# A change to a kernel

A Trainium2 kernel in raw Bass. Each change is traced through the code before it is run; then its result is given, and at the end why.

## The inputs

From the reference program:

~~~python
D_MODEL = 1024
BATCH = 1
SEQ = 512
DEPTH = 2
CHUNK = 64
Q_BLOCK = 128
HEAD_DIM = 64
D_MIX = D_MODEL
A_HEADS = 6
A_LEFT_CHUNKS = 8
A_REL_MAX = 128
A_NUM_REL = CHUNK + A_REL_MAX
B_HEADS = 5
IDX_HEADS = 8
IDX_DIM = 32
TOPK_MAX = 256
C_HEADS = 5
C_Q_RANK = 384
C_KV_RANK = 256
C_NOPE = 64
C_ROPE = 32
C_V = 64
D_FF = 2816
ROPE_THETA = 10000.0
EPS = 1e-6
NEG = -1e30
A_W = A_HEADS * HEAD_DIM
B_W = B_HEADS * HEAD_DIM
C_W = C_HEADS * C_V
IN_SIZES = (A_W, A_W, A_W, B_W, B_W, B_W, IDX_HEADS * IDX_DIM, IDX_DIM, IDX_HEADS,
            C_Q_RANK, C_KV_RANK, C_ROPE)
D_IN = 3 * A_W + 3 * B_W + IDX_HEADS * IDX_DIM + IDX_DIM + IDX_HEADS + C_Q_RANK + C_KV_RANK + C_ROPE
DEPTH_2 = 1
N_MEM = 256
FOX_HEADS = D_MODEL // HEAD_DIM
FOX_W = FOX_HEADS * HEAD_DIM
SB_HEADS = D_MODEL // HEAD_DIM
SB_W = SB_HEADS * HEAD_DIM
LRU_W = D_MODEL
LRU_BLOCKS = D_MODEL // HEAD_DIM
LRU_BW = LRU_W // LRU_BLOCKS
LRU_CONV = 4
LRU_C = 8.0
MEM_HEADS = 4
MEM_W = MEM_HEADS * MEM_HD
def setup_inputs(seed=0):
    out = dict(first_inputs(seed))
    for name, value in second_inputs(seed + 1).items():
        if name != "x":
            out[name + "_2"] = value
    return out
def setup_inputs(seed=0):
    import zlib
    import numpy as np
    out = dict(_drawn_inputs(seed))
    spreads = {}
    factors = {'ffn1_norm': 3.017,
     'mix_norm': 2.918,
     'a_rel_bias': 4.658,
     'c_q_norm': 8.0,
     'c_kv_norm': 8.0,
     'ffn2_norm': 3.848,
     'attn_norm_g_2': 6.161,
     'mem_norm_g_2': 8.0,
     'fox_q_norm_g_2': 8.0,
     'fox_k_norm_g_2': 8.0,
     'lru_conv_b_2': 4.781,
     'lru_b_a_2': 46.94,
     'lru_b_x_2': 40.879,
     'mem_q_norm_g_2': 8.0,
     'mem_k_norm_g_2': 8.0,
     'b_gate_2': 29.943,
     'ffn_norm_g_2': 14.202,
     'ffn_conv_b_2': 40.447}
    for name, (base, spread) in spreads.items():
        noise = np.random.default_rng([zlib.crc32(name.encode()), seed]).standard_normal(out[name].shape)
        drawn = base * np.exp(spread * noise) if base else spread * noise
        out[name] = __import__('jax').numpy.asarray(drawn.astype(out[name].dtype))
    for name, factor in factors.items():
        out[name] = (out[name] * factor).astype(out[name].dtype)
    return out
~~~

## The kernel

This version passes the check below. Parts that the changes do not touch are left out, as marked.

~~~python
from contextlib import ExitStack
import numpy as np
import concourse.bass as bass
from concourse import mybir
F32 = mybir.dt.float32
F32R = mybir.dt.float32r
ACT = mybir.ActivationFunctionType
ALU = mybir.AluOpType
P = 128
S = 512
D = 1024
KT = D // P
TT = S // P
# ... lines 14 to 17 left out
CHUNK = 64
# ... lines 19 to 23 left out
AQ, AK, AV, BQ, BK, BV, IQ, IK, IW, CQ, CKV, CKR = (
# ... lines 25 to 28 left out
(W_FINAL, W_ATTN, W_MEM, W_FFN, W_FQ, W_FK, W_MQ, W_MK, W_CW, W_CB, W_BA, W_BX, W_LAM, W_BG, W_FW, W_FB,
 W_BF) = np.cumsum([0, 8, 8, 8, 8, 1, 1, 2, 2, 32, 8, 8, 8, 8, 32, 66, 22]).tolist()
NV2 = W_BF + 1
C_ID, C_R64, C_R32, C_J, C_TRI, C_NEG1, C_CAUSAL, C_STRICT, NCON = 0, 1, 2, 3, 4, 5, 6, 7, 8
U_GU, U_DN = 2 * FT, FT
# ... lines 34 to 40 stand in the diff
U_WO = U_WOA + 3
U_FFN2 = U_WO + KT
U_LAYER = U_FFN2 + U_FFN
assert U_LAYER % RING == 0
BLOCK2 = LAYERS * U_LAYER
# ... lines 46 to 64 left out
def build(nc, A, out):
# ... lines 66 to 108 left out
    B = [nc.alloc_psum_tensor(f"bank{i}", [P, S], F32) for i in range(8)]
# ... lines 110 to 171 left out
        for _ in norm_act_parts(act, *args):
            pass
    def norm_pe(pe, *args):
        for _ in norm_pe_parts(pe, *args):
            pass
    def norm_dve(dve, *args):
        for _ in norm_dve_parts(dve, *args):
            pass
    def norm_act_parts(act, src, n, width, dim, t0, n0, ready, stat_bank, dst=None):
# ... lines 181 to 186 left out
        act.activation(RS[:, 0, 0:width // P], stat_bank[:, 0:width // P], ACT.Sqrt,
                       bias=EPSC[:, 0:1], scale=1.0 / dim).then_inc(nm_rt, 1)
# ... lines 189 to 212 left out
    def norm_dve_parts(dve, src, n, width, gain, t0, n0, bc_bank, dst=None):
# ... lines 214 to 236 left out
    def norm_pool(pool, n, t0, dst, width=S):
# ... lines 238 to 246 left out
    def normed(e, n0, k):
        e.wait_ge(nm_lo_odd if k % 2 else nm_lo_even, n0 * (KT // 2) + (k // 2 + 1))
# ... lines 249 to 258 left out
    def down_sp(sp, q, c, wd):
        def rows(qq, cc, k):
# ... lines 261 to 310 left out
        def tile(qq, cc, bank, ready=None):
# ... lines 312 to 326 left out
    def down_pe(pe, q, c, f):
        def rows(qq, cc, k, start=False, stop=False, order=range(KT)):
# ... lines 329 to 342 left out
        rows(q, c, 0, start=True, order=[4, 5, 6, 7, 0, 1, 2, 3])
# ... lines 344 to 353 left out
    QA = g("a_q", 0, [P, 3, S])
    KA = g("a_k", 6, [P, 3, S])
    VA = g("a_v", 12, [P, TT, 384])
    QB = g("b_q", 18, [P, 3, S])
    KB_ = g("b_k", 24, [P, 3, S])
    VB = g("b_v", 30, [P, TT, 328])
    IQT = g("index_q", 36, [P, 2, S])
# ... lines 361 to 366 left out
    KC = g("c_k", 70, [P, 5, S])
# ... lines 368 to 370 left out
    CQR = g("c_q_raw", 48, [P, 3, S])
    CKVR = g("c_kv_raw", 58, [P, 2, S])
# ... lines 373 to 395 left out
    WI = sb("index_weights", [P, TT, 8])
    M8 = sb("eight_largest", [P, 8])
    pj_mm = sem("projected")
    pj_ev = sem("projection_read")
    post_mm = sem("post_mm")
    post_done = sem("post_done")
# ... lines 402 to 405 left out
    sc_rl = sem("index_relu")
# ... lines 407 to 429 left out
    def item(unit, kind, dst, M=P, kt=KT, col=0, stride=P, scale=1.0, rows=None, cos=0, units=1, computed=None,
             shared=False, scaled_rows=None):
        computed = computed or (rows.stop if rows else M)
        def columns(w, c, k):
            tile = w[:, slot(c + (k if units == 2 else 0)), :]
            a = k * stride + col
            return tile[:, a:a + computed]
        return dict(unit=unit, kind=kind, dst=dst, M=M, kt=kt, columns=columns, scale=scale, units=units,
                    rows=rows or slice(0, M), cos=cos, computed=computed, shared=shared, scaled_rows=scaled_rows)
    def posts(items):
# ... lines 440 to 461 stand in the diff
              scale=c_scale, rows=slice(64, 96), cos=2) for h in range(5)]
        + [item(2, "copy", KC[0:64, h, :], M=64, kt=2, col=h * P, stride=0, units=2) for h in range(5)]
        + [item(2, "v", VCV[:, :, h * 64:(h + 1) * 64], M=64, kt=2, col=h * P + 64, stride=0, units=2)
           for h in range(5)])
    N_I1, N_I2 = len(first_items), len(first_items) + len(second_items)
    N_P1, N_P2 = len(posts(first_items)), len(posts(first_items)) + len(posts(second_items))
    N_ITEMS, N_POSTS = N_I2 + len(c_items), N_P2 + len(posts(c_items))
    def unit_starts(items, s):
        return s == 0 or items[s]["unit"] != items[s - 1]["unit"]
    def unit_ends(items, s):
        return s == len(items) - 1 or items[s]["unit"] != items[s + 1]["unit"]
    def alone(items, s):
        return unit_starts(items, s) and unit_ends(items, s) and items[s]["units"] == 1
    def banked(items, s):
        return sum(1 for t in range(s + 1) if not alone(items, t) and not items[t]["shared"])
    N_M1, N_M2 = banked(first_items, len(first_items) - 1), banked(second_items, len(second_items) - 1)
    N_MM = N_M1 + N_M2 + banked(c_items, len(c_items) - 1)
    class Banks:
        def __init__(self, proj, post, stat=None):
            self.proj, self.post, self.stat_bank = proj, post, stat
        def acc(self, items, s):
            at = s - 1 if items[s]["shared"] else s
            return B[self.proj[at % len(self.proj)]]
        def acc_free(self, items, s):
            last = s - len(self.proj)
            return last + 1 if 0 <= last and last + 1 < s and items[last + 1]["shared"] else last
        def out(self, r):
            return B[self.post[r % len(self.post)]]
        def stat(self, hn, r, n):
            if self.stat_bank is None:
                return self.out(r)[:, 0:n]
            return B[self.stat_bank][:, (hn % 2) * 64:(hn % 2) * 64 + n]
# ... lines 494 to 499 stand in the diff
    def project_act(*args, **kw):
        for _ in project_act_parts(*args, **kw):
            pass
    def project_dve(*args, **kw):
# ... lines 504 to 510 stand in the diff
            if hook:
                hook(pe, s)
            if s < len(items):
                x = items[s]
                if unit_starts(items, s):
                    split_ready(pe, q, c + x["unit"] + x["units"] - 1)
                if not x["shared"]:
                    pe.wait_ge(pj_ev, p0 + (banks.acc_free(items, s) + 5))
# ... lines 519 to 524 stand in the diff
                                        x["columns"](WH, c + x["unit"], k), x["columns"](WL, c + x["unit"], k),
                                        xh(k, s), xl(k, s), k == 0, k == x["kt"] - 1)
                    last.then_inc(w_used if alone(items, s) else pj_mm, 1)
                    if not alone(items, s) and (unit_ends(items, s) or items[s + 1]["shared"]):
                        pe.drain()
                        pe.sem_inc(w_used, x["units"])
            if thirds and (s >= len(items) or items[s]["shared"]):
                yield
                yield
            if s - 2 >= 0 and s - 2 < len(items) and items[s - 2]["kind"] == "hnorm":
                rr, hn, nc_ = todo[s - 2]
                pe.wait_ge(hn_rr, hn + 1)
                pe.wait_ge(post_done, r0 + (rr + 3 - len(banks.post)))
                for t in range(width // P):
                    src = RR[:, rr % 2, t:t + 1].to_broadcast([P, P]) if nc_ == 1 else TMP[:, t * P:(t + 1) * P]
                    last = pe.transpose(banks.out(rr)[:, t * P:(t + 1) * P], src, c_block(C_ID))
                last.then_inc(post_mm, 1)
            if 1 <= s <= len(items) and items[s - 1]["kind"] not in ("copy", "skip"):
                x = items[s - 1]
                r += 1
                M, rows = x["M"], x["rows"]
                if r == 0 and post_ready:
                    post_ready(pe)
                pe.wait_ge(pj_ev, p0 + (s + 4))
                if x["kind"] == "hnorm":
                    hn = hn0 + x["hn"]
                    todo[s - 1] = (r, hn, x["nc"])
                    stat = banks.stat(x["hn"], r, width // P * x["nc"])
                    if banks.stat_bank is None:
                        pe.wait_ge(post_done, r0 + (r + 3 - len(banks.post)))
# ... lines 555 to 561 left out
                    yield
                    continue
                pe.wait_ge(post_done, r0 + (r + 3 - len(banks.post)))
                pass_wait(pe)
                bank = banks.out(r)
                if x["kind"] == "v":
                    for t in range(width // P):
                        last = pe.transpose(bank[:, t * M:(t + 1) * M], T[rows, r % 2, t * P:(t + 1) * P],
                                            CON[rows, C_ID, rows])
                else:
                    src = T[0:M, r % 2, 0:S] if x["kind"] == "rope" else x["dst"][x["rows"]] \
                        if x["dst"].shape[0] == M else x["dst"]
                    last = pe.matmul(bank[0:M, :], CON[rows, C_R32 if x["cos"] else C_R64, 0:M], src,
                                     start=True, stop=True)
                last.then_inc(post_mm, 1)
            yield
    def project_act_parts(act, q, c, items, p0, r0, width=S, hn0=0, hook=None, m0=0, banks=ALONE):
        act.drain()
        r = -1
        for s in range(len(items) + (2 if hook else 1)):
            if hook:
                hook(act, s)
            if s < len(items):
                x = items[s]
                if unit_starts(items, s):
                    hi(act, q, c + x["unit"] + AHEAD)
                M = x["M"]
                src = banks.acc(items, s)[x["rows"] if in_ring(x) else slice(0, M), 0:width]
                if alone(items, s):
                    act.wait_ge(w_used, q * RING + (c + x["unit"] + 5))
                elif not x["shared"]:
                    act.wait_ge(pj_mm, m0 + banked(items, s))
                dst = x["dst"]
                if x["kind"] not in ("copy", "skip"):
                    r += 1
                if in_ring(x):
                    act.wait_ge(post_done, r0 + (r + 1))
                    dst = T[x["rows"], r % 2, 0:width]
                elif dst.shape[0] < M:
                    src = banks.acc(items, s)[x["rows"], 0:width]
                if "free" in x and not in_ring(x):
                    act.wait_ge(*x["free"])
                if "sqb" in x:
                    act.wait_ge(hn_st, hn0 + (x["hn"] + len(x["pair"])))
                    act.activation(dst, src, ACT.Copy, scale=x["scale"])
                    act.activation(SG[:, x["sqb"], 0:width], src, ACT.Square).then_inc(pj_ev, 1)
                else:
                    act.activation(dst, src, ACT.Copy, scale=x["scale"]).then_inc(pj_ev, 1)
                if unit_ends(items, s) and x["units"] == 2:
                    hi(act, q, c + x["unit"] + 1 + AHEAD)
            if 1 <= s <= len(items) and items[s - 1]["kind"] == "hnorm":
                x = items[s - 1]
                n = width // P * x["nc"]
                act.wait_ge(hn_st, hn0 + x["hn"] + 3)
                rr = r_of(items, s - 1)
                act.activation(RS[:, rr % 2, 0:n], banks.stat(x["hn"], rr, n), ACT.Sqrt,
                               bias=EPSC[:, 0:1], scale=1.0 / x["dim"]).then_inc(hn_rt, 1)
            yield
    def r_of(items, s):
        return sum(1 for y in items[:s] if y["kind"] not in ("copy", "skip"))
    def second_unit(dve, q, c, items, s):
        if unit_ends(items, s) and items[s]["units"] == 2:
            lo(dve, q, c + items[s]["unit"] + 1 + AHEAD)
    def project_dve_parts(dve, q, c, items, p0, r0, width=S, hn0=0, hook=None, banks=ALONE):
        dve.drain()
        for s in range(len(items) + 2):
            if hook:
                hook(dve, s - 1)
            if s < len(items) and unit_starts(items, s):
                lo(dve, q, c + items[s]["unit"] + AHEAD)
            if s >= 2 and items[s - 2]["kind"] == "hnorm":
                x = items[s - 2]
                r = r_of(items, s - 2)
                dve.wait_ge(post_mm, r0 + (r + 1))
# ... lines 636 to 638 left out
                last.then_inc(post_done, 1)
            if 1 <= s <= len(items) and items[s - 1]["kind"] not in ("copy", "skip"):
                x = items[s - 1]
                M, rows = x["M"], x["rows"]
                r = r_of(items, s - 1)
                if x["kind"] == "hnorm":
                    n = width // P * x["nc"]
                    dve.wait_ge(hn_rt, hn0 + x["hn"] + 1)
# ... lines 647 to 654 left out
                dve.wait_ge(post_mm, r0 + (r + 1))
                bank = banks.out(r)
                if x["kind"] == "v":
                    if "free" in x:
                        dve.wait_ge(*x["free"])
                    dve.tensor_copy(x["dst"], bank[:, 0:width // P * M].rearrange("p (t m) -> p t m", m=M)
                                    ).then_inc(post_done, 1)
                    if s < len(items):
                        second_unit(dve, q, c, items, s)
                    yield
                    continue
                src = T[0:M, r % 2, 0:S] if x["kind"] == "rope" else x["dst"][rows] \
                    if x["dst"].shape[0] == M else x["dst"]
                dst = x["dst"] if x["kind"] == "rope" else src
                dve.tensor_tensor(TMP[rows, :], bank[rows, :], ROPE[rows, x["cos"] + 1, :], ALU.mult)
                dve.tensor_tensor(dst, src, ROPE[rows, x["cos"], :], ALU.mult)
                dve.drain()
                last = dve.tensor_tensor(dst, dst, TMP[rows, :], ALU.add)
                if x["scaled_rows"]:
                    dve.drain()
                    last = dve.tensor_scalar(dst[x["scaled_rows"]], dst[x["scaled_rows"]], 0.125, None, ALU.mult)
                last.then_inc(post_done, 1)
# ... lines 677 to 679 left out
            yield
    def woven(n_a, n_b, a, b):
        for i in range(n_a):
            for _ in range((i + 1) * n_b // n_a - i * n_b // n_a):
                next(b, None)
            next(a, None)
        for _ in a:
            pass
        for _ in b:
            pass
    def mix_sp(sp, l, q, w_in, w_uq, w_ukv, w_out):
        for t in range(N_MIX):
            load_cols(sp, q, U_MIX + t, w_in, t * P)
# ... lines 693 to 697 left out
        sp.wait_ge(hv_done, l * HEADS + 7)
        pass_wait(sp)
        sp.dma_start(x_flat, dram_x).then_inc(x_back, 16)
        for k in range(3):
            load(sp, q, U_WOA + k, RAW[:, slot(U_WOA + k), :], w_out[k * P:(k + 1) * P, :])
        for m in range(KT):
            load(sp, q, U_WO + m, raw_tile(U_WO + m, 5, P),
# ... lines 705 to 733 stand in the diff
        for x, i, h in scores_at(s):
            score, relu = SEL[:, i, 0:(i + 1) * P], relu_tile(x)[:, 0:(i + 1) * P]
            dve.wait_ge(sc_rl, x0 + (x + 3))
            if h == 0:
                dve.tensor_scalar(score, relu, WI[:, i, 0:1], None, ALU.mult).then_inc(sc_acc, 1)
            else:
                dve.scalar_tensor_tensor(score, relu, WI[:, i, h:h + 1], score, ALU.mult, ALU.add
                                         ).then_inc(sc_acc, 1)
            dve.drain()
    def select_rounds(dve):
        for i in range(1, TT):
# ... lines 745 to 748 left out
            for _ in range(P // 8):
# ... lines 750 to 753 left out
                yield
            dve.tensor_scalar(score, score, TAKEN / 1.5, NEG, ALU.is_gt, ALU.mult)
            dve.drain()
    def step(i, width, qk, mask, v, out, group, kts=None):
        return dict(i=i, width=width, qk=qk, mask=mask, v=v, out=out, group=group, kts=width // P)
    def head_steps(q, k, half, mask, group, bank, extra=None):
        steps = []
        for i in range(TT):
            w = (i + 1) * P
            cols = slice(i * P, w)
# ... lines 764 to 769 left out
    def v_halves(tile, at=slice(0, 3, 2)):
# ... lines 771 to 773 left out
    def half_rows(half):
        return slice(64 * half, 64 * half + 64)
    a_steps, a_jobs = [], []
    for g_ in range(3):
        for half in range(2):
            rows = half_rows(half)
            a_steps += head_steps((QH[rows, g_ % 2, :], QAL[rows, g_, :]), (KH[rows, g_ % 2, :], KAL[rows, g_, :]),
                                  half, lambda i, w, half=half: BM[:, half, S - w:S], g_, 3)
        a_jobs += [[(QA[:, g_, :], QH[:, g_ % 2, :], QAL[:, g_, :])], [(KA[:, g_, :], KH[:, g_ % 2, :], KAL[:, g_, :])],
                   v_job(VA[:, :, g_ * P:(g_ + 1) * P])]
# ... lines 784 to 790 left out
    def b_head(h, half, place_, slot_, group):
        rows = half_rows(h % 2)
# ... lines 793 to 812 left out
    N_STEPS = len(a_steps) + len(cb_steps)
    HEADS, JOBS = N_STEPS // TT, len(a_jobs) + len(cb_jobs)
# ... lines 815 to 820 left out
        def __init__(self, scores, turned, n_turned, probs, parts=None, late=False):
# ... lines 822 to 831 left out
    WITH_PROJECTIONS = Places(lambda n, w: B[n % 2][:, 0:w], lambda m, a, b: B[2 + 2 * (m % 2)][:, a:b], 2,
                              lambda m, w: (GU[:, 0, 0:w], GU[:, 1, 0:w], PROB2[:, 0:w], PROB3[:, 0:w])[m % 4], PT_X)
    IN_CB = Places(lambda n, w: B[n % 2][:, 0:w], lambda m, a, b: B[(2, 3, 6)[m % 3]][:, a:b], 3,
                   lambda m, w: (SG[:, 0, 0:w], SG[:, 1, 0:w], TMP[:, 0:w], T[:, 0, 0:w])[m % 4], PT_CB, late=True)
    def split_act(act, jobs, j, s0, waits=()):
        for w in waits:
            act.wait_ge(*w)
        for raw, hi_, lo_ in jobs[j]:
            last = act.activation(hi_, raw, ACT.Copy)
        last.then_inc(sp_hi, 1)
    def split_pool(pool, jobs, j, s0):
        pool.wait_ge(sp_hi, s0 + (j + 1))
        for raw, hi_, lo_ in jobs[j]:
            last = pool.tensor_tensor(lo_, raw, hi_.bitcast(F32), ALU.subtract)
        last.then_inc(sp_lo, 1)
    def attend_pe(*args, **kw):
        for _ in attend_pe_parts(*args, **kw):
            pass
    def attend_act(*args, **kw):
        for _ in attend_act_parts(*args, **kw):
            pass
    def attend_dve(*args, **kw):
        for _ in attend_dve_parts(*args, **kw):
# ... lines 855 to 861 left out
    def attend_pe_parts(pe, steps, n0, l0, h0, s0, y0, at, hook=None, banks=2):
        for n in range(len(steps) + at.rounds):
# ... lines 864 to 877 left out
            if n >= at.used and (n - at.used) % TT == 0 and n - at.used < len(steps):
                h = (n - at.used) // TT
                x = steps[h * TT]
                if h % 2 == 0:
                    pe.wait_ge(sp_lo, s0 + (3 * (h // 2) + 3))
                    pe.wait_ge(y_lo, y0 + (h // 2 + 3 - banks))
                pe.wait_ge(pl_done, l0 + (TT * h + TT + 2))
# ... lines 885 to 902 left out
    def attend_act_parts(act, steps, n0, h0, s0, y_of, jobs, waits, at, hook=None):
        act.drain()
        pairs = len(jobs) // 3
        for n in range(len(steps) + at.rounds):
            if hook:
                hook(act, n)
            if n < len(steps):
                w = steps[n]["width"]
                act.wait_ge(smax_done, n0 + (n + 3))
                p = at.probs(n, w)
                act.activation(p, p, ACT.Exp, bias=MX[:, n % 4:n % 4 + 1], scale=-1.0,
                               accum_out=SUM[:, n % 4:n % 4 + 1]).then_inc(exp_done, 1)
            for m in turned_at(n - at.copied, len(steps), at.late):
                w = steps[m]["width"]
                act.wait_ge(tr_done, n0 + (m + 3))
                if m % TT == 0:
                    act.wait_ge(hv_done, h0 + (m // TT + 1))
                act.activation(at.block(0, steps[m]), at.turned(m, 0, w).rearrange("p (k c) -> p k c", c=P), ACT.Copy
                               ).then_inc(pt_done, 1)
            pair = pair_taken(n - TT - at.used, len(steps))
            if pair is not None:
                act.wait_ge(hv_done, h0 + (2 * pair + 3))
                for bank, dst_hi, dst_lo in y_of(steps[8 * pair]["group"]):
                    act.activation(dst_hi, B[bank][:, :], ACT.Copy).then_inc(y_hi, 1)
            if n < len(steps):
                pair = n // 8
                if n % 8 == 5:
                    if pair > 0:
                        split_act(act, jobs, 3 * pair + 2, s0, waits(3 * pair + 2) + [(hv_done, h0 + (2 * pair + 1))])
                    if pair + 1 < pairs:
                        used = [(qk_done, n0 + 8 * (pair - 1) + 8)] if pair else []
                        split_act(act, jobs, 3 * (pair + 1), s0, waits(3 * (pair + 1)) + used)
                if n % 8 == 6 and pair + 1 < pairs:
                    split_act(act, jobs, 3 * (pair + 1) + 1, s0, waits(3 * (pair + 1) + 1))
            yield
    def attend_dve_parts(dve, steps, n0, y0, y_of, at, hook=None):
        dve.drain()
        for n in range(len(steps) + at.rounds):
# ... lines 941 to 945 left out
            if n < len(steps):
# ... lines 947 to 953 left out
                dve.tensor_tensor_reduce(out=at.probs(n, w), in0=at.scores(n, w), in1=x["mask"],
                                         scale=-1.0, scalar=3.0e38, op0=ALU.add, op1=ALU.min,
# ... lines 956 to 1030 left out
    def mem_dve_parts(dve, steps, n0, y0, y_of, per_group, at):
        dve.drain()
        for n in range(len(steps) + LAG + 3):
            if n < len(steps):
# ... lines 1035 to 1039 left out
                dve.tensor_tensor_reduce(out=at.probs(n, w), in0=at.scores(n, w), in1=x["mask"],
                                         scale=-1.0, scalar=3.0e38, op0=ALU.add, op1=ALU.min,
# ... lines 1042 to 1062 left out
    def layer_y(group):
# ... lines 1064 to 1066 left out
    def bias_dma(pool, l, h):
        if h >= 2:
            pool.wait_ge(smax_done, l * N_STEPS + (TT * (h - 1) + 2))
            pass_wait(pool)
        pool.dma_start(BM[:, h % 2, :], A["bias"][bass.ds(l * 6 + h, 1)].rearrange("a p s -> (a p) s")
                       ).then_inc(bm_in[h % 2], 16)
# ... lines 1073 to 1077 left out
    def a_output_pe(pe, l, q, m):
# ... lines 1079 to 1082 left out
        for k in range(3):
            yh, yl = y_tile(k)
            last = products(pe, B[(5, 7)[m % 2]][:, :], U_WOA + k, slice(m * P, (m + 1) * P), yh, yl, k == 0, k == 2)
# ... lines 1086 to 1097 left out
    def out_pe(pe, q, c, x0, ready, tiles):
        for m in range(KT):
            split_ready(pe, q, c + m)
            if m >= 4:
                pe.wait_ge(x_done, x0 + (m - 3))
            for k, (xh, xl) in enumerate(tiles):
                if m == 0:
                    ready(pe, k)
                last = products(pe, B[m % 4][:, :], c + m, slice(k * P, (k + 1) * P), xh, xl, k == 0,
# ... lines 1107 to 1115 left out
    N_T, N_N = 8 + 8 + 3 + 2 + 8, 5
    XL = 3 * KT
    N_A = len(a_steps)
    def cq_tile(k):
        return CQR[:, k, :]
    def ckv_tile(k):
# ... lines 1122 to 1137 stand in the diff
            next(norms[n], None)
    dram_x = nc.dram_tensor("parked_x", (P, KT * S), F32, kind="Internal").ap()
    x_flat = X[:, :, :].rearrange("p k s -> p (k s)")
    def matrix(l, n):
# ... lines 1142 to 1147 left out
    def layer_act(act, l):
        q = l * QL
        norm_act(act, x_tile, KT, S, D, l * N_T, l * N_N, lambda e, k: e.wait_ge(x_done, l * XL + (k + 1)), B[0],
                 h_parts())
        ffn_act(act, q, 0, l * 2)
        norm_act(act, x_tile, KT, S, D, l * N_T + 8, l * N_N + 1,
                 lambda e, k: e.wait_ge(x_done, l * XL + (KT + k + 1)), B[0], h_parts())
        def relu_used(e, k):
            if k == 0:
                e.wait_ge(sc_acc, l * N_SC + (N_SC + 2))
        no_wait = lambda e, k: None
# ... lines 1159 to 1179 stand in the diff
            if s in C_SPLITS:
                e.drain()
                j = C_SPLITS[s]
                e.wait_ge(kr_done, l * 4 + 4)
                split_act(e, cb_jobs, j, l * JOBS + len(a_jobs), [(post_done, l * N_POSTS + (N_P2 + (3, 3, 8)[j] + 2))])
        project_act(act, q, U_UQ, c_items, l * N_ITEMS + N_I2, l * N_POSTS + N_P2, m0=l * N_MM + N_M1 + N_M2,
                    hook=c_hook)
# ... lines 1187 to 1190 left out
        attend_act(act, cb_steps, l * N_STEPS + N_A, l * HEADS + 6, l * JOBS + len(a_jobs), layer_y, cb_jobs,
                   lambda j: [(post_done, l * N_POSTS + (N_POSTS + 2)), (k4_in, l * 16 + 16)], IN_CB, hook=out_hook)
        for m in range(KT):
            hi(act, q, U_WO + m + AHEAD)
        norm_act(act, x_tile, KT, S, D, l * N_T + 21, l * N_N + 4,
                 lambda e, k: e.wait_ge(x_done, l * XL + (2 * KT + k + 1)), B[4], h_parts())
        ffn_act(act, q, U_FFN2, l * 2 + 1)
    def layer_dve(dve, l):
        q = l * QL
        dve.tensor_copy(VC[:, :], VL[:, bass.ds(l, 1), :].rearrange("p a c -> p (a c)"))
        norm_dve(dve, x_tile, KT, S, lambda k: VC[:, V_FFN1 + k:V_FFN1 + k + 1], l * N_T, l * N_N, B[1], h_parts())
        ffn_dve(dve, q, 0, l * 2)
        x_update_dve(dve, l * 2, 0.5)
        norm_dve(dve, x_tile, KT, S, lambda k: VC[:, V_MIX + k:V_MIX + k + 1], l * N_T + 8, l * N_N + 1, B[1], h_parts())
        dve.wait_ge(rope_in, l * 16 + 16)
        pass_wait(dve)
        rounds = select_rounds(dve)
        norms = (norm_dve_parts(dve, cq_tile, 3, S, lambda k: VC[:, V_CQ + k:V_CQ + k + 1], l * N_T + 16,
# ... lines 1209 to 1224 stand in the diff
        woven(A_ROUNDS, len(second_items) + 2,
              attend_dve_parts(dve, a_steps, l * N_STEPS, l * 8, layer_y, WITH_PROJECTIONS, hook=hook),
              project_dve_parts(dve, q, U_MIX + N_FIRST, second_items, l * N_ITEMS + N_I1, l * N_POSTS + N_P1,
# ... lines 1228 to 1239 stand in the diff
        out_dve(dve, q, U_WO)
        norm_dve(dve, x_tile, KT, S, lambda k: VC[:, V_FFN2 + k:V_FFN2 + k + 1], l * N_T + 21, l * N_N + 4, B[5], h_parts())
        ffn_dve(dve, q, U_FFN2, l * 2 + 1)
        x_update_dve(dve, l * 2 + 1, 0.5)
        dve.drain()
    def layer_pool(pool, l):
# ... lines 1246 to 1249 left out
        pool.dma_start(ROPE[:, :, :], A["rope"].rearrange("p (a s) -> p a s", s=S)).then_inc(rope_in, 16)
        bias_dma(pool, l, 0)
        bias_dma(pool, l, 1)
# ... lines 1253 to 1256 left out
        pool.wait_ge(post_done, l * N_POSTS + 3)
# ... lines 1258 to 1260 left out
        for j in range(3):
            split_pool(pool, a_jobs, j, l * JOBS)
        bias_dma(pool, l, 2)
        split_pool(pool, a_jobs, 3, l * JOBS)
# ... lines 1265 to 1278 stand in the diff
        pool.wait_ge(smax_done, l * N_STEPS + (N_A + 2))
        pass_wait(pool)
        pool.drain()
        for h in range(1, 5):
            pool.tensor_copy(KC[64:96, h, :], KC[64:96, 0, :]).then_inc(kr_done, 1)
        pool.drain()
        for j in range(len(cb_jobs)):
            split_pool(pool, cb_jobs, j, l * JOBS + len(a_jobs))
        norm_pool(pool, KT, l * N_T + 21, h_parts())
        ffn_pool(pool, l * 2 + 1)
    def layer_pe(pe, l):
        q = l * QL
        hh, hl = h_parts()
        norm_pe(pe, KT, S, l * N_T, l * N_N, B[0], B[1])
        ffn_pe(pe, q, 0, l * 2, lambda e, k: normed(e, l * N_N, k))
        norm_pe(pe, KT, S, l * N_T + 8, l * N_N + 1, B[0], B[1])
        def index_ready(e):
            e.wait_ge(ik_in, l * 48 + 48)
            e.wait_ge(post_done, l * N_POSTS + (4 + 2))
        norms = (norm_pe_parts(pe, 3, S, l * N_T + 16, l * N_N + 2, B[7], B[7]),
# ... lines 1299 to 1318 stand in the diff
        for k in range(2):
            normed(pe, l * N_N + 3, k)
        project_pe(pe, q, U_UQ, c_items, l * N_ITEMS + N_I2, l * N_POSTS + N_P2,
                   lambda k, s: (cq_parts if s < 5 else ckv_parts)[0](k),
                   lambda k, s: (cq_parts if s < 5 else ckv_parts)[1](k))
        pe.wait_ge(post_done, l * N_POSTS + (N_POSTS + 2))
        def out_hook(e, n):
            if n % TT == 2 and n // TT < KT:
                a_output_pe(e, l, q, n // TT)
        attend_pe(pe, cb_steps, l * N_STEPS + N_A, l * N_STEPS + N_A, l * HEADS + 6, l * JOBS + len(a_jobs), l * 8 + 3,
                  IN_CB, hook=out_hook, banks=1)
        out_pe(pe, q, U_WO, l * XL + 2 * KT, lambda e, k: e.wait_ge(y_lo, l * 8 + (8 + 2)),
               [y_tile(k) for k in range(3, 8)])
        norm_pe(pe, KT, S, l * N_T + 21, l * N_N + 4, B[4], B[5])
        ffn_pe(pe, q, U_FFN2, l * 2 + 1, lambda e, k: normed(e, l * N_N + 4, k))
# ... lines 1334 to 1349 left out
    FXV = g("pair_v", 80, [P, 4, TT, P])
# ... lines 1351 to 1421 left out
    def fox_pair_items(pair, unit, hn, free=None):
# ... lines 1423 to 1459 left out
    for g_ in range(8):
        for half in range(2):
            rows, h_ = half_rows(half), 2 * g_ + half
# ... lines 1463 to 1527 left out
    def branch_pe(pe, c, b, ready):
        hh, hl = h_parts()
# ... lines 1530 to 1555 left out
    def sb_pe(pe, first):
        for n in range(len(sb_seq) + 6):
            if n < len(sb_seq):
# ... lines 1559 to 1561 left out
                if n % 8 == 0:
                    p = n // 8
                    pe.wait_ge(post_done, RS1 + (p - 1 if p >= 2 else 0) + 2)
                    pe.wait_ge(pj_ev, PS1 + (3 * (p - 1) if p >= 2 else 0) + 4)
# ... lines 1566 to 1754 left out
    def lru_pe(pe, c):
        hh, hl = h_parts()
# ... lines 1757 to 1812 left out
    def up2_pe(pe, c, f, h_ready):
        hh, hl = h_parts()
        def tile(i, cc, bank, ready=None):
# ... lines 1816 to 1861 left out
    def block2_act(act):
# ... lines 1863 to 1873 left out
        act.activation(f, f, ACT.Exp, scale=-1.0)
# ... lines 1875 to 1899 left out
        act.activation(LT[:, 0, :], LT[:, 1, :], ACT.Exp, scale=-1.0).then_inc(lam_e, 1)
# ... lines 1901 to 1989 left out
    def block2_pe(pe):
        hh, hl = h_parts()
# ... lines 1992 to 2008 left out
        pe.wait_ge(post_done, RF + 2)
# ... lines 2010 to 2021 left out
        woven(SB_WOVEN, 3 * (len(sb_items1) + 2), sb_pe(pe, lambda e: e.wait_ge(mx_done, 2 * KT + 2)),
# ... lines 2023 to 2026 left out
        out_pe(pe, 0, C0 + U_OUT2, X0, lambda e, k: e.wait_ge(ml_done, k + 2), [(hh(k), hl(k)) for k in range(KT)])
# ... lines 2028 to 2031 left out
    def _(sp):
# ... lines 2033 to 2040 left out
    def _(act):
# ... lines 2042 to 2056 left out
    def _(dve):
# ... lines 2058 to 2077 left out
    def _(pool):
# ... lines 2079 to 2087 left out
    def _(pe):
# ... lines 2089 to 2096 left out
def constants():
# ... lines 2098 to 2112 left out
    def rope(d):
        inv = np.float32(10000.0) ** (-np.arange(0, d, 2, dtype=np.float32) / np.float32(d))
        ang = np.arange(S, dtype=np.float32)[None, :] * inv[np.arange(P) % (d // 2)][:, None]
        return [np.cos(ang), np.sin(ang)]
    return (np.ascontiguousarray(con.reshape(P, -1), dtype=np.float32),
            np.ascontiguousarray(np.stack(rope(64) + rope(32), 1).reshape(P, -1), dtype=np.float32))
def lay_out(inputs):
# ... lines 2120 to 2135 left out
         columns(a["ffn_conv_w_2"][0].reshape(-1)), columns(a["ffn_conv_b_2"][0]), bf], 1)
    rel = np.clip(S - 1 - np.arange(5 * P), -(CHUNK - 1), P) + (CHUNK - 1)
    skew = np.arange(S)[None, :] + (P - 1 - np.arange(P))[:, None]
    arrays["bias"] = a["a_rel_bias"][:, :, rel][:, :, skew].reshape(LAYERS * 6, P, S)
# ... lines 2140 to 2146 stand in the diff
    arrays["con"], arrays["rope"] = constants()
    for n in ("ffn1_w_gate", "ffn1_w_up", "ffn1_w_down", "c_w_uq", "c_w_ukv", "w_out", "ffn2_w_gate",
              "ffn2_w_up", "ffn2_w_down"):
        arrays[n] = a[n]
    for n in ("w_in_2", "lru_w_a_2", "lru_w_x_2", "w_mem_kv_2", "w_branch_2", "w_out_2", "w_up_2", "w_down_2"):
# ... lines 2152 to 2164 left out
~~~

## The check

Each version is built for the chip and then run in the instruction-level simulator with its race detector on. The run must end, and the outputs must be finite and agree with the reference within bounds. A version can fail by a data race, a semaphore race, a deadlock, NaN or inf, wrong values, a read of memory that it has not written, or a refusal by the build. The simulator fills memory that was never written with NaN and refuses most reads of bytes that still belong to an earlier tile.

## Change 1, to the kernel above

~~~diff
--- before.py
+++ after.py
@@ -34,7 +34,7 @@
 U_FFN = U_GU + U_DN
 U_MIX = U_FFN
 N_MIX = 25
-N_FIRST = 12
+N_FIRST = 6
 U_UQ = U_MIX + N_MIX
 U_UKV = U_UQ + 2
 U_WOA = U_UKV + 2
@@ -440,22 +440,24 @@
         return [x for x in items if x["kind"] != "copy"]
     def in_ring(x):
         return x["kind"] in ("rope", "v")
+    def a_group(g_, unit):
+        return [item(unit, "copy", QA[:, g_, :], scale=CHUNK ** -0.5), item(unit + 1, "copy", KA[:, g_, :]),
+                item(unit + 2, "v", VA[:, :, g_ * P:(g_ + 1) * P])]
     first_items = (
         [item(0, "rope", IKT[0:32, :], M=32, cos=2, computed=40),
          item(0, "v", VB[:, :, 320:328], M=8, rows=slice(32, 40), shared=True)]
         + [item(1 + t, "rope", IQT[:, t, :], scale=32 ** -0.5, cos=2) for t in range(2)]
-        + [item(3 + t, "copy", QA[:, t, :], scale=CHUNK ** -0.5) for t in range(3)]
-        + [item(6 + t, "copy", KA[:, t, :]) for t in range(3)]
-        + [item(9 + t, "v", VA[:, :, t * P:(t + 1) * P]) for t in range(3)])
+        + a_group(0, 3))
     second_items = (
-        [item(t, "copy", CQR[:, t, :]) for t in range(3)]
-        + [item(3 + t, "copy", CKVR[:, t, :]) for t in range(2)]
-        + [item(5 + t, "rope", QB[:, t, :], scale=0.125) for t in range(2)]
-        + [item(7 + t, "rope", KB_[:, t, :]) for t in range(2)]
-        + [item(9, "rope", QB[:, 2, :], scaled_rows=slice(0, 64))]
-        + [item(10 + t, "v", VB[:, :, t * P:(t + 1) * P]) for t in range(2)]
-        + [item(12, "v", VB[:, :, 256:320], M=64, computed=96),
-           item(12, "rope_in_place", KC[64:96, 0, :], M=96, rows=slice(64, 96), cos=2, shared=True)])
+        a_group(1, 0) + a_group(2, 3)
+        + [item(6 + t, "copy", CQR[:, t, :]) for t in range(3)]
+        + [item(9 + t, "copy", CKVR[:, t, :]) for t in range(2)]
+        + [item(11 + t, "rope", QB[:, t, :], scale=0.125) for t in range(2)]
+        + [item(13 + t, "rope", KB_[:, t, :]) for t in range(2)]
+        + [item(15, "rope", QB[:, 2, :], scaled_rows=slice(0, 64))]
+        + [item(16 + t, "v", VB[:, :, t * P:(t + 1) * P]) for t in range(2)]
+        + [item(18, "v", VB[:, :, 256:320], M=64, computed=96),
+           item(18, "rope_in_place", KC[64:96, 0, :], M=96, rows=slice(64, 96), cos=2, shared=True)])
     c_scale = 96 ** -0.5
     c_items = (
         [item(h // 3, "rope_in_place", QC[0:96, h, :], M=96, kt=3, col=(h % 3) * 96, stride=288 if h < 3 else 192,
@@ -494,6 +496,7 @@
     ALONE = Banks((0, 1, 2, 3), (4, 5), 6)
     WOVEN = Banks((5,), (6, 7))
     WOVEN_SB = Banks((5,), (6,))
+    FIRST = Banks((0, 1, 2, 3), (4, 6))
     def project_pe(*args, **kw):
         for _ in project_pe_parts(*args, **kw):
             pass
@@ -504,7 +507,7 @@
         for _ in project_dve_parts(*args, **kw):
             pass
     def project_pe_parts(pe, q, c, items, p0, r0, xh, xl, ready=None, width=S, hn0=0, post_ready=None, hook=None,
-                         banks=ALONE, thirds=False):
+                         banks=ALONE, thirds=False, third_hook=None):
         r = -1
         todo = {}
         for s in range(len(items) + 2):
@@ -519,6 +522,8 @@
                     for k in range(x["kt"]):
                         if thirds and k in (3, 6):
                             yield
+                        if third_hook and k % 3 == 0:
+                            third_hook(pe, 3 * s + k // 3)
                         if ready and s == 0:
                             ready(pe, k)
                         last = product3(pe, banks.acc(items, s)[0:x["computed"], 0:width],
@@ -705,29 +710,28 @@
                  w_out[3 * P:8 * P, m * P:(m + 1) * P].rearrange("(k p) c -> p k c", p=P))
     score_steps = [(i, h) for i in range(1, TT) for h in range(8)]
     N_SC = len(score_steps)
-    SC_FROM, SC_EACH = 5, 3
+    SC_EACH = 3
     def relu_tile(x):
         return CSC[x // 2 % 2][:, :] if x % 2 else SG[:, x // 2 % 2, :]
     def scores_at(s):
-        first = SC_EACH * (s - SC_FROM)
-        return [(x, *score_steps[x]) for x in range(first, first + SC_EACH) if 0 <= x < N_SC]
-    def score_pe(pe, x0, s, ready):
-        if s == SC_FROM:
+        return [(x, *score_steps[x]) for x in range(SC_EACH * s, SC_EACH * s + SC_EACH) if 0 <= x < N_SC]
+    def score_pe(pe, x0, x, ready):
+        if x == 0:
             ready(pe)
-        for x, i, h in scores_at(s):
+        if x < N_SC:
+            i, h = score_steps[x]
             rows = slice(32 * (h % 4), 32 * (h % 4) + 32)
-            pe.wait_ge(sc_rl, x0 + (x + 1))
-            pe.matmul(B[6 + x % 2][:, 0:(i + 1) * P], IQT[rows, h // 4, i * P:(i + 1) * P],
+            pe.wait_ge(sc_rl, x0 + (x + 2))
+            pe.matmul(B[7][:, 0:(i + 1) * P], IQT[rows, h // 4, i * P:(i + 1) * P],
                       IKT[rows, 0:(i + 1) * P], start=True, stop=True).then_inc(sc_mm, 1)
     def score_act(act, x0, s):
         for x, i, h in scores_at(s):
             act.wait_ge(sc_mm, x0 + (x + 1))
             if x >= 4:
                 act.wait_ge(sc_acc, x0 + (x - 1))
-            act.activation(relu_tile(x)[:, 0:(i + 1) * P], B[6 + x % 2][:, 0:(i + 1) * P], ACT.Relu
-                           ).then_inc(sc_rl, 1)
+            act.activation(relu_tile(x)[:, 0:(i + 1) * P], B[7][:, 0:(i + 1) * P], ACT.Relu).then_inc(sc_rl, 1)
     def score_dve(dve, x0, s):
-        if s == SC_FROM:
+        if s == 0:
             dve.drain()
             dve.tensor_scalar(WI[:, :, :], VB[:, :, 320:328], 8 ** -0.5, None, ALU.mult)
             dve.drain()
@@ -1122,16 +1126,23 @@
         return CKVR[:, k, :]
     cq_parts = (lambda k: CQH[:, k, :]), (lambda k: CQL[:, k, :])
     ckv_parts = (lambda k: CKH[:, k, :]), (lambda k: CKL[:, k, :])
-    NORMS_ACT = {4: (0,), 6: (0,), 8: (0, 1), 10: (1,), 12: (1,)}
-    NORMS_PE = NORMS_DVE = {5: (0,), 7: (0,), 9: (1,), 11: (1,)}
-    A_SPLITS = {13: (0, 1), 14: (2,)}
+    NORMS_ACT = {10: (0,), 12: (0,), 14: (0, 1), 16: (1,), 18: (1,)}
+    NORMS_PE = NORMS_DVE = {11: (0,), 13: (0,), 15: (1,), 17: (1,)}
+    A_SPLITS = {7: (0, 1), 8: (2,)}
     C_SPLITS = {8: 0, 12: 1, 15: 2}
-    N_AV = r_of(first_items, 10) + 1
+    def a_job_waits(l):
+        def waits(j):
+            g_, part = divmod(j, 3)
+            if part < 2:
+                return [(pj_ev, l * N_ITEMS + (N_I1 + 3 * (g_ - 1) + part + 1 + 4))]
+            return [(post_done, l * N_POSTS + (N_P1 + g_ + 2))]
+        return waits
     IN_FIRST = Banks((5,), (6,))
     def next_round(rounds, n):
         for _ in range(n):
             next(rounds, None)
     A_ROUNDS = len(a_steps) + 2
+    B_FROM, N_ROUNDS = 5 * TT, (TT - 1) * (P // 8) + 1
     OUT_SPLITS = {16: 0, 38: 1}
     def next_parts(norms, at, s):
         for n in at.get(s, ()):
@@ -1159,21 +1170,21 @@
         norms = (norm_act_parts(act, cq_tile, 3, S, 384, l * N_T + 16, l * N_N + 2, relu_used, B[7], cq_parts),
                  norm_act_parts(act, ckv_tile, 2, S, 256, l * N_T + 19, l * N_N + 3, no_wait, B[7], ckv_parts))
         def first_hook(e, s):
-            score_act(e, l * N_SC, s)
             if s in A_SPLITS:
                 e.drain()
                 for j in A_SPLITS[s]:
-                    split_act(e, a_jobs, j, l * JOBS, [(post_done, l * N_POSTS + (N_AV + 2))])
-        project_act(act, q, U_MIX, first_items, l * N_ITEMS, l * N_POSTS, m0=l * N_MM, hook=first_hook)
+                    split_act(e, a_jobs, j, l * JOBS, [(post_done, l * N_POSTS + (N_P1 + 2))] if j == 2 else [])
+        project_act(act, q, U_MIX, first_items, l * N_ITEMS, l * N_POSTS, m0=l * N_MM, hook=first_hook, banks=FIRST)
         def second_hook(e, s):
-            if s in (4, 8):
+            score_act(e, l * N_SC, s)
+            if s in (10, 14):
                 e.drain()
             next_parts(norms, NORMS_ACT, s)
         act.wait_ge(x_parked, l * 16 + 16)
         pass_wait(act)
         woven(A_ROUNDS, len(second_items) + 2,
-              attend_act_parts(act, a_steps, l * N_STEPS, l * HEADS, l * JOBS, layer_y, a_jobs,
-                               lambda j: [(post_done, l * N_POSTS + (N_P1 + 2))], WITH_PROJECTIONS),
+              attend_act_parts(act, a_steps, l * N_STEPS, l * HEADS, l * JOBS, layer_y, a_jobs, a_job_waits(l),
+                               WITH_PROJECTIONS),
               project_act_parts(act, q, U_MIX + N_FIRST, second_items, l * N_ITEMS + N_I1, l * N_POSTS + N_P1,
                                 m0=l * N_MM + N_M1, hook=second_hook, banks=IN_FIRST))
         def c_hook(e, s):
@@ -1209,16 +1220,14 @@
                                 l * N_N + 2, B[7], cq_parts),
                  norm_dve_parts(dve, ckv_tile, 2, S, lambda k: VC[:, V_CKV + k:V_CKV + k + 1], l * N_T + 19,
                                 l * N_N + 3, B[7], ckv_parts))
-        def first_hook(e, s):
-            score_dve(e, l * N_SC, s)
-            next_round(rounds, 1 if 8 <= s <= 12 else 0)
-        project_dve(dve, q, U_MIX, first_items, l * N_ITEMS, l * N_POSTS, hook=first_hook)
+        project_dve(dve, q, U_MIX, first_items, l * N_ITEMS, l * N_POSTS, banks=FIRST)
         bias_dve(dve, l, 0)
         def hook(e, n):
             if n % TT == 3 and n // TT + 1 < 6:
                 bias_dve(e, l, n // TT + 1)
-            next_round(rounds, 1 + n % 2)
+            next_round(rounds, 1 if n >= 4 else 0)
         def second_hook(e, s):
+            score_dve(e, l * N_SC, s)
             next_parts(norms, NORMS_DVE, s)
         dve.wait_ge(x_parked, l * 16 + 16)
         pass_wait(dve)
@@ -1228,12 +1237,11 @@
                                 hook=second_hook, banks=IN_FIRST))
         project_dve(dve, q, U_UQ, c_items, l * N_ITEMS + N_I2, l * N_POSTS + N_P2,
                     hook=lambda e, s: next_round(rounds, 1))
-        for _ in rounds:
-            pass
         lo(dve, q, U_WOA + 2)
         def out_hook(e, n):
             if n in OUT_SPLITS:
                 lo(e, q, U_WO + OUT_SPLITS[n])
+            next_round(rounds, 1 if n < B_FROM - 1 else N_ROUNDS if n == B_FROM - 1 else 0)
             if n % TT == 3 and n // TT < KT:
                 a_output_dve(e, l, n // TT)
         attend_dve(dve, cb_steps, l * N_STEPS + N_A, l * 8 + 3, layer_y, IN_CB, hook=out_hook)
@@ -1265,14 +1273,13 @@
         split_pool(pool, a_jobs, 4, l * JOBS)
         bias_dma(pool, l, 3)
         bias_dma(pool, l, 4)
-        split_pool(pool, a_jobs, 5, l * JOBS)
-        split_pool(pool, a_jobs, 6, l * JOBS)
+        for j in range(5, 8):
+            split_pool(pool, a_jobs, j, l * JOBS)
+        bias_dma(pool, l, 5)
         norm_pool(pool, 3, l * N_T + 16, cq_parts)
-        split_pool(pool, a_jobs, 7, l * JOBS)
-        bias_dma(pool, l, 5)
         norm_pool(pool, 2, l * N_T + 19, ckv_parts)
         split_pool(pool, a_jobs, 8, l * JOBS)
-        pool.wait_ge(post_done, l * N_POSTS + (N_P1 + 5 + 2))
+        pool.wait_ge(post_done, l * N_POSTS + (N_P1 + 7 + 2))
         pass_wait(pool)
         pool.dma_start(KB_[0:64, 2, :], QB[64:128, 2, :]).then_inc(k4_in, 16)
         pool.wait_ge(post_done, l * N_POSTS + (N_P2 + 2))
@@ -1299,20 +1306,21 @@
                  norm_pe_parts(pe, 2, S, l * N_T + 19, l * N_N + 3, B[7], B[7]))
         project_pe(pe, q, U_MIX, first_items, l * N_ITEMS, l * N_POSTS,
                    lambda k, s: hh(k), lambda k, s: hl(k),
-                   ready=lambda e, k: normed(e, l * N_N + 1, k),
-                   hook=lambda e, s: score_pe(e, l * N_SC, s, index_ready))
-        pe.wait_ge(pj_ev, l * N_ITEMS + (N_I1 + 4))
-        pe.wait_ge(post_done, l * N_POSTS + (N_P1 + 2))
-        pe.wait_ge(sc_rl, l * N_SC + (N_SC + 2))
+                   ready=lambda e, k: normed(e, l * N_N + 1, k), banks=FIRST)
+        def first_scores(e, n):
+            if n == 0:
+                e.wait_ge(pj_ev, l * N_ITEMS + (N_I1 + 4))
+                e.wait_ge(post_done, l * N_POSTS + (N_P1 + 2))
         def second_hook(e, s):
-            if s == 9:
+            if s == 15:
                 e.wait_ge(nm_hf, l * N_T + 19)
             next_parts(norms, NORMS_PE, s)
         woven(A_ROUNDS, 3 * (len(second_items) + 2),
               attend_pe_parts(pe, a_steps, l * N_STEPS, l * N_STEPS, l * HEADS, l * JOBS, l * 8, WITH_PROJECTIONS,
-                              banks=1),
+                              hook=first_scores, banks=1),
               project_pe_parts(pe, q, U_MIX + N_FIRST, second_items, l * N_ITEMS + N_I1, l * N_POSTS + N_P1,
-                               lambda k, s: hh(k), lambda k, s: hl(k), hook=second_hook, banks=IN_FIRST, thirds=True))
+                               lambda k, s: hh(k), lambda k, s: hl(k), hook=second_hook, banks=IN_FIRST, thirds=True,
+                               third_hook=lambda e, x: score_pe(e, l * N_SC, x, index_ready)))
         pe.wait_ge(pj_ev, l * N_ITEMS + (N_I2 + 4))
         pe.wait_ge(post_done, l * N_POSTS + (N_P2 + 2))
         pe.wait_ge(y_lo, l * 8 + (3 + 2))
@@ -2140,7 +2148,11 @@
     w = a["w_in"]
     def blank(n):
         return np.zeros((LAYERS, D, n), np.float32)
-    parts = [w[:, :, IK:IK + 40], blank(88), w[:, :, IQ:IQ + 256], w[:, :, AQ:AQ + 1152], w[:, :, CQ:CQ + 640],
+    parts = [w[:, :, IK:IK + 40], blank(88),
+             w[:, :, IQ:IQ + 256]]
+    for g_ in range(3):
+        parts += [w[:, :, c:c + P] for c in (AQ + g_ * P, AK + g_ * P, AV + g_ * P)]
+    parts += [w[:, :, CQ:CQ + 640],
              w[:, :, BQ:BQ + 256], w[:, :, BK:BK + 256], w[:, :, BQ + 256:BQ + 320], w[:, :, BK + 256:BK + 320],
              w[:, :, BV:BV + 320], w[:, :, CKR:CKR + 32], blank(32)]
     arrays["w_mix"] = np.concatenate(parts, 2)
~~~

### Trace

1. Hunks in order.
   - `N_FIRST` goes from 12 to 6, which moves the unit split between the two projection phases.
   - `a_group` is new. `first_items` shrinks and `second_items` grows, touching QA, KA, VA, CQR and the unit numbers.
   - `FIRST = Banks((0, 1, 2, 3), (4, 6))` is new.
   - `project_pe_parts` gains `third_hook`, called at k = 0, 3, 6.
   - The scores: `SC_FROM` is removed, `score_pe` takes one x, the score bank is only B[7], and the wait becomes `sc_rl` at x+2.
   - The norm and split tables are shifted, and `a_job_waits`, `B_FROM` and `N_ROUNDS` are added.
   - `layer_act`, `layer_dve` and `layer_pe` move the scores into the second phase, which is woven with A attention.
   - The select rounds move into the C and B attention.
   - The Pool order and the `post_done` threshold ahead of the copy that raises `k4_in` change.
   - The `w_mix` columns are permuted.

2. Item and unit counts. `first_items` has 2+2+3 = 7 items on units 0..5. `second_items` has 6+3+2+2+2+1+2+2 = 20 items on units 0..18. 6+19 = 25 = `N_MIX`. `parts` gives IK (unit 0), IQ (1, 2), three Q/K/V triples (3..11), CQ and CKV (12..16), BQ (17, 18), BK (19, 20), the mixed unit (21) and BV with CKR (22..24). Second unit 6 is global unit 12, and 18 is 24. The layout agrees with the items.

3. Post counts. The first phase has five posts (IKT, VB tail, IQT twice, VA0) and the second has 11, so `N_P2` stays 16. The copy of B head 4 waits for `N_P1 + 7 + 2`. The first seven second posts are VA1, VA2, QB0, QB1, KB0, KB1, QB2, and the base is 2. QB2 and KB rows are therefore ready.

4. Banks. Do FIRST's post banks 4 and 6 meet the woven phase? Turned blocks use B[2] and B[4], IN_FIRST uses 5 and 6, and scores use 7. The first post of IN_FIRST waits `post_done` at r0+2, which is every first-phase post. `first_scores` waits for all `pj_ev` and `post_done` of the first phase at n = 0. PE, ACT and DVE all pass `banks=FIRST`. No collision shows.

5. Score semaphores with one bank. `sc_rl` has base 2, since DVE waits x+3 for relu x. PE waits `x0 + (x + 2)`, so x = 0 passes at the base and x = 1 needs relu 0 finished. ACT's `sc_acc` wait at x−1 asks for accumulations 0..x−4, which suits four relu tiles. As a protection of bank 7 the counts are right. The question left is whether the engines can reach each other in the woven order.

6. PE weave, first round. `woven(A_ROUNDS, 3 * (len(second_items) + 2), ...)` is `woven(26, 66, ...)`, taking `a_steps` as 6 heads × TT = 24. At i = 0 the inner range is 66 // 26 = 2, and both `next(b, None)` come before `next(a, None)`.
   - First next: s = 0, k = 0 calls `third_hook(pe, 0)`, which issues score 0. k = 1 and 2 follow, and at k = 3 the generator yields.
   - Second next: it resumes after that yield at k = 3 and calls `third_hook(pe, 1)`. `score_pe` issues `pe.wait_ge(sc_rl, x0 + (x + 2))`, i.e. x0 + 3, so it needs one relu beyond the base.
   - Only afterwards does `next(a)` run `attend_pe_parts` n = 0 and issue the first QK matmul.

7. ACT weave, first round. `woven(A_ROUNDS, len(second_items) + 2, ...)` is `woven(26, 22, ...)`. At i = 0 the inner range is 22 // 26 = 0, so no projection step comes first. `next(a)` runs `attend_act_parts` n = 0, which issues `act.wait_ge(smax_done, n0 + (n + 3))` = n0 + 3. At i = 1 the count is 44 // 26 − 0 = 1, and only then does `project_act_parts` s = 0 call `second_hook`, then `score_act`, which holds relu 0.

8. Is `smax_done` at n0 + 3 already met? Its base is 2: `bias_dma` waits `TT * (h - 1) + 2` for h−1 finished heads, and Pool waits `N_A + 2` for all A steps. Threshold n0 + 3 therefore needs softmax step 0. DVE forms it from `at.scores(0, w)`, which is B[0], with `tensor_tensor_reduce`. That bank's step-0 scores come from the QK matmul of PE's `attend_pe_parts` n = 0. DVE's `qk_done` wait stands in lines left out, but the printed read of B[0] is the softmax input itself.

9. Closing the loop. PE stands at `sc_rl` ≥ x0 + 3 before QK 0. The increment is the ACT.Relu of score 0, issued by ACT after its wait for `smax_done` ≥ n0 + 3. That needs DVE's step 0, which needs QK 0, queued behind PE's own wait.
   - Could another path issue relu 0 earlier? `first_hook` on ACT no longer calls `score_act`; only `second_hook` does.
   - Could PE run past the wait? The Trainium skill's TensorE page lets the queue pull only LDWEIGHTS ahead, with matmuls in program order, so QK 0 cannot pass it.

   The cycle does not depend on timing.

10. Did the old order have this? Formerly all scores ran inside the unwoven first projection, where `project_act` called `score_act` with no attention waits in between. The old PE line `pe.wait_ge(sc_rl, l * N_SC + (N_SC + 2))` also came before the weave. With two banks and threshold x+1, score 1 would have needed no relu at all. Both the move and the single bank are new here.

11. Remaining places.
   - Norm tables shift by 6, as CQR moves from item 0 to item 6. ACT s = 10 follows items 6..8.
   - A-job waits: item 3(g−1)+part for Q and K, and g second-phase posts for V. These match.
   - Select rounds begin at DVE n = 4, by which point 5·22 // 26 = 4 projection steps have passed (hooks −1..2, x 0..8), covering x 0..7 of row block 1.
   - Whether B heads start at step 20 of `cb_steps`, and where CSC and SEL lie, stands in left-out lines.

12. Weighing. The first-round cycle PE → ACT → DVE → PE is certain on every schedule and comes in layer 0, before any output. It precedes every lesser doubt, such as the aliases of CSC. The version is expected to hang at the start of the woven second phase.

Verdict before the run: it deadlocks (chance of passing: 4 in 100).

### Result

The version deadlocked.

~~~text
DeadlockException: Deadlock detected!
simulate(): machine quiescent with 29 timeline(s) still parked — deadlock:
  core 0 I-10808: parked on SemWait { wait: SyncWait { sync_type: semaphore, id: 142, ant_name: Some("index_relu"), wait_mode: sem_ge_reg, wait_value: None, wait_reg: Some("PE_tmp_10805") }, receive_overhead_ns: 29 }
  core 0 I-1861: parked on SemWait { wait: SyncWait { sync_type: semaphore, id: 155, ant_name: Some("scores_masked"), wait_mode: sem_ge_reg, wait_value: None, wait_reg: Some("Activation_tmp_1858") }, receive_overhead_ns: 8 }
[cut]
~~~

## Trying a fix

Steps 6 to 9 found this cycle: PE is parked on `index_relu`, which is `sc_rl`, and Activation on `scores_masked`, the `smax_done` wait. The second score of an item must follow the third in which ACT's matching step is guaranteed; rounds 1, 6 and 7 repeat the slip.

~~~diff
--- before.py
+++ after.py
@@ -523,6 +523,6 @@
                         if thirds and k in (3, 6):
                             yield
-                        if third_hook and k % 3 == 0:
-                            third_hook(pe, 3 * s + k // 3)
+                        if third_hook and k in (0, 6, 7):
+                            third_hook(pe, 3 * s + max(0, k - 5))
                         if ready and s == 0:
                             ready(pe, k)
~~~

PE runs 66(n+1)//26 thirds before QK n, ACT 22(n+1)//26 items before softmax step n. So whenever an item's last third precedes QK n, ACT's relus for that item precede its wait. Scores 3s+1 and 3s+2 now sit in that third, after its yield, and still before item s+1 waits for `pj_ev`. All 24 scores remain. Aliases of CSC or IQT in left-out lines, now live during A attention, are the main remaining risk. Chance of passing: 66 in 100.

The patched version passed the check.

The run confirms that the patch removes the hang; the patched version was not run on a chip. The second score of each item goes from the second third to the last, while the third score only moves from k = 6 to k = 7 inside the last third. It cures the fault, since every score keeps its wait and only its place changes. Given up is the even spread of scores over the thirds. "`scores_masked`, the `smax_done` wait" is a guess at a left-out naming line. "must follow the third" is too strong: the patch puts the score inside that third, and relus issued earlier on ACT would serve too.

## Why change 1 failed

Each engine runs its own queue in order, and a wait holds everything behind it. `woven` puts a round's projection steps, if there are any, ahead of its attention step. Before the change every score ran in the first projection, ahead of any attention wait, and that order protected these lines.

A chip would hang too: the Trainium skill lists unsatisfiable semaphore waits as a hang, and matmuls stay in program order.

The trace in hindsight. The forecast reached the real cause; steps 6 to 9 decided it, and their numbers hold.

One loose claim stands in step 1: "The select rounds move into the C and B attention". The A hook (`1 if n >= 4 else 0`) and the C projection still run them; the remainder goes to the later attention.

Step 8 inferred the left-out `qk_done` wait from the read of B[0]; the printed part of the message does not show DVE's wait. The doubts over CSC, SEL and the start of the B heads rested on left-out lines. The patched version leaves those placements alone and passed, and no second fault showed.

To carry over. When work is moved into a weave that interleaves two streams per engine, list the rounds of every engine side by side, and not only the first ones: here rounds 6 and 7 had the same slip. Check that no step stands in its queue behind a wait that can be met only after another engine has that step's result, especially where the weave ratios differ.
